# A change to a kernel

A Trainium2 kernel in raw Bass. Each change is traced through the code before it is run; then its result is given, and at the end why.

## The inputs

From the reference program:

~~~python
D_MODEL = 1024
BATCH = 1
SEQ = 512
DEPTH = 2
N_MIXERS = 2
N_A_LAYERS = (DEPTH + 1) // 2
N_B_LAYERS = DEPTH // 2
HG_EXPAND = 128
HG_HEADS = D_MODEL // HG_EXPAND
HG_KDIM = HG_EXPAND
HG_VDIM = D_MODEL // HG_HEADS
HG_CHUNK = 32
ATT_HEAD_DIM = 128
ATT_HEADS = D_MODEL // ATT_HEAD_DIM
DILATED_GROUPS = ((128, 1), (512, 4), (2048, 16))
N_GROUPS = len(DILATED_GROUPS)
ATT_QKV_COLS = N_GROUPS * 3 * ATT_HEADS * ATT_HEAD_DIM
ROPE_THETA = 500000.0
ROPE_DIM = ATT_HEAD_DIM // 4
D_FF = -(-(8 * D_MODEL) // (3 * 256)) * 256
NORM_EPS = 1e-6
ATT_HEADS_2 = 8
ATT_KV_HEADS = 2
ATT_HEAD_DIM_2 = 64
ATT_GROUP = ATT_HEADS_2 // ATT_KV_HEADS
WINDOW = 128
ATT_BLOCK = 128
ROPE_DIM_2 = ATT_HEAD_DIM_2 // 4
M_HEADS = 4
M_QK_DIM = 64
M_V_DIM = 128
M_CHUNK = 64
D_FF_2 = 4 * D_MODEL
EPS = 1e-6
ATT_Q_W = ATT_HEADS_2 * ATT_HEAD_DIM_2
ATT_KV_W = ATT_KV_HEADS * ATT_HEAD_DIM_2
M_QK_W = M_HEADS * M_QK_DIM
M_V_W = M_HEADS * M_V_DIM
D_IN = sum(IN_WIDTHS)
def setup_inputs(seed=0):
    out = dict(first_inputs(seed))
    for name, value in second_inputs(seed + 1).items():
        if name != "x":
            out[name + "_2"] = value
    return out
def setup_inputs(seed=0):
    import zlib
    import numpy as np
    out = dict(_drawn_inputs(seed))
    spreads = {}
    factors = {'norm_mix_2': 6.487,
     'att_q_norm_2': 8.0,
     'att_k_norm_2': 8.0,
     'att_sinks_2': 34.363,
     'm_head_norm_2': 8.0,
     'norm_ffn_2': 3.713}
    for name, (base, spread) in spreads.items():
        noise = np.random.default_rng([zlib.crc32(name.encode()), seed]).standard_normal(out[name].shape)
        drawn = base * np.exp(spread * noise) if base else spread * noise
        out[name] = jnp.asarray(drawn.astype(out[name].dtype))
    for name, factor in factors.items():
        out[name] = (out[name] * factor).astype(out[name].dtype)
    return out
~~~

## The kernel

This version passes the check below. Parts that the changes do not touch are left out, as marked.

~~~python
import concourse.bass as bass
import numpy as np
from concourse import mybir
from contextlib import ExitStack
F32 = mybir.dt.float32
F32R = mybir.dt.float32r
BF16 = mybir.dt.bfloat16
U16 = mybir.dt.uint16
I32 = mybir.dt.int32
ACT = mybir.ActivationFunctionType
ALU = mybir.AluOpType
AX = mybir.AxisListType.X
P = 128
S = 512
D = 1024
KT = D // P
TB = S // P
NEG = -1.0e30
EPS = 1e-6
HG_HEADS, HG_CHUNK = 8, 32
ATT_HEADS, GROUPS = 8, 3
ATT_SCALE = 128 ** -0.5
ROPE_THETA = 500000.0
FF1 = 2816
FF1_TILES = (12, 10)
SW_HEADS, SW_DIM = 8, 64
M_HEADS, M_CHUNK, M_DK = 4, 64, 64
FF2 = 4096
Z = {"q_a": 0, "k_a": 512, "v_a": 640, "q_m": 768, "k_m": 1024, "v_m": 1280, "o_m": 1792, "if": 2304, "gate": 2312}
ADA_BLOCKS = 12
ADA_FIRST = 4
def constants():
    r = np.arange(P)
    f = {}
    f["ident"] = np.eye(P)
    f["ones"] = np.ones((P, P))
    f["half"] = (r[:, None] // 64 == r[None, :] // 64)
    s, c = r[:, None], r[None, :]
    mask32 = (s // HG_CHUNK == c // HG_CHUNK) & (s <= c)
    inv = ROPE_THETA ** (-np.arange(0, 32, 2, dtype=np.float32) / np.float32(32))
    freq = np.zeros((P, 1), np.float32)
    freq[:32, 0] = np.tile(inv.astype(np.float32), 2)
    f["freq"] = freq
    sign = np.zeros((P, 1))
    sign[:16], sign[16:32] = -1, 1
    f["sign"] = sign
    q8 = np.zeros((P, 2))
    q8[:64, 0] = q8[64:, 1] = M_DK ** -0.5
    f["q8"] = q8
    first = {k: np.asarray(v, np.float32) for k, v in f.items()}
    g = {"mask32": mask32}
    inv2 = ROPE_THETA ** (-np.arange(0, 16, 2, dtype=np.float32) / np.float32(16))
    ang = np.arange(S, dtype=np.float32)[None, :] * inv2.astype(np.float32)[:, None]
    cos2, sin2 = np.ones((P, S)), np.zeros((P, S))
    for h in (0, 64):
        cos2[h:h + 8] = cos2[h + 8:h + 16] = np.cos(ang)
        sin2[h:h + 8], sin2[h + 8:h + 16] = -np.sin(ang), np.sin(ang)
    g["cos2"], g["sin2"] = cos2, sin2
    sel = []
    for kv in range(2):
        for half in range(2):
            m = np.zeros((P, P))
            m[kv * 64 + np.arange(64), half * 64 + np.arange(64)] = 1
            sel.append(m)
    g["selk"] = np.concatenate(sel, 1)
    sel4 = np.zeros((P, M_HEADS, P))
    for h in range(M_HEADS):
        sel4[h, h] = 1
    g["sel4"] = sel4.reshape(P, -1)
    second = {k: np.asarray(v, np.float32) for k, v in g.items()}
    q, k = r[:, None], r[None, :]
    n = lambda ok: np.where(ok, 0.0, NEG)
    off1, off2 = n((q - k) % 4 == 0), n((q - k) % 16 == 0)
    d1, d2 = n(((q - k) % 4 == 0) & (k <= q)), n(((q - k) % 16 == 0) & (k <= q))
    causal = n(k <= q)
    prev0 = n(k >= q)
    m = {"dil": np.concatenate([off1, off1, off1, d1, off2, off2, off2, d2, prev0, causal], 1)}
    prevw = n(k > q)
    full = np.full((P, P), NEG)
    m["sw"] = np.concatenate([full, causal, prevw, causal, prevw, causal, prevw, causal], 1)
    md = n((q // M_CHUNK == k // M_CHUNK) & (q <= k))
    m["ml"] = np.tile(md, (1, TB))
    m["identb"] = np.eye(P)
    masks = {k2: (np.ascontiguousarray(v, np.float32).view(np.uint32) >> 16).astype(np.uint16) for k2, v in m.items()}
    return first, second, masks
def pack(parts):
    at, where = 0, {}
    for k, v in parts.items():
        where[k] = (at, at + v.shape[1])
        at += v.shape[1]
    return np.ascontiguousarray(np.concatenate(list(parts.values()), 1)), where
class Counts:
    def __init__(self, eng):
        self.eng, self.seen, self.given = eng, {}, {}
    def take(self, sem, n=1):
        self.seen[sem] = self.seen.get(sem, 0) + n
        self.eng.wait_ge(sem, self.seen[sem])
    def skip(self, sem, n):
        self.seen[sem] = self.seen.get(sem, 0) + n
    def at(self, sem):
        return self.seen.get(sem, 0)
    def give(self, ins, sem, n=1):
        ins.then_inc(sem, n)
        self.given[sem] = self.given.get(sem, 0) + n
    def made(self, sem, n):
        self.given[sem] = self.given.get(sem, 0) + n
    def own(self, sem):
        self.eng.wait_ge(sem, self.given[sem])
def gemm_plan():
    plan, order = {}, []
    def add(name, blocks, ktiles, evictor):
        chunks = -(-ktiles // 4)
        order.append(name)
        plan[name] = dict(blocks=blocks, chunks=chunks, ktiles=ktiles, evictor=evictor)
    def ffn1(l):
        for half, n in enumerate(FF1_TILES):
            add(f"ffn_in{l}{half}", n // 2, KT, "dve")
            add(f"ffn_out{l}{half}", 2, n, "dve")
# ... lines 119 to 139 left out
    for name in order:
        g = plan[name]
        g.update(c0=c, t0=t, inner0=inner, mine=freed[g["evictor"]], other=freed["dve" if g["evictor"] == "act" else "act"])
        c += g["blocks"] * g["chunks"]
        inner += g["blocks"] * (g["chunks"] - 1)
        t += 4 * g["blocks"]
        freed[g["evictor"]] += 4 * g["blocks"]
    return plan, order, c
def build(nc, a, out, where1, where2, where3, stop=None):
    plan, order, n_chunks = gemm_plan()
    if stop is not None:
        order = order[:order.index(stop) + 1]
        n_chunks = plan[stop]["c0"] + plan[stop]["blocks"] * plan[stop]["chunks"]
    ctx = ExitStack()
    def sb(name, shape, dt=F32, stack=None):
        return (stack or ctx).enter_context(nc.sbuf_tensor(name, shape, dt))
    def sem(name):
        return ctx.enter_context(nc.semaphore(name))
    with ctx:
        hT = sb("hT", [P, KT, S])
        yT = sb("yT", [P, KT, S])
        u_hi, u_lo = sb("u_hi", [P, KT, S], F32R), sb("u_lo", [P, KT, S], F32R)
        raw = [sb(f"raw{i}", [P, 4, 512]) for i in range(2)]
        w_hi = [sb(f"w_hi{i}", [P, 4, 512], F32R) for i in range(2)]
        w_lo = [sb(f"w_lo{i}", [P, 4, 512], F32R) for i in range(2)]
        tmp = sb("tmp", [P, 8, S])
        con1 = sb("con1", [P, max(v[1] for v in where1.values())])
        cols_a, cols_b = sb("cols_a", [P, P]), sb("cols_b", [P, P])
        mod, mix, cond, lbc = sb("mod", [P, 96]), sb("mix", [P, 64]), sb("cond", [P, KT]), sb("lbc", [P, 3, KT])
        sinks, gbias, stat = sb("sinks", [P, 16]), sb("gbias", [4, 4]), sb("stat", [P, 24])
        rstd = sb("rstd", [P, 3, TB])
        with ExitStack() as room:
            masks = sb("masks", [P, max(v[1] for v in where3.values())], U16, room)
            cosT, sinT = sb("cosT", [P, S], F32, room), sb("sinT", [P, S], F32, room)
            sel4, selk = sb("sel4", [P, 512], F32, room), sb("selk", [P, 4, P], F32, room)
        ada_raw = sb("ada_raw", [P, 2, 4, 512])
        ada_room = ExitStack()
        acc, mask32 = sb("acc", [P, 512], F32, ada_room), sb("mask32_sb", [P, P], F32, ada_room)
        with ExitStack() as room:
            hg_q, hg_f, hg_g = (sb(n, [P, 8, S], F32, room) for n in ("hg_q", "hg_f", "hg_g"))
            hg_v = sb("hg_v", [P, TB, D], F32, room)
            decay = sb("decay", [P, HG_HEADS, S // HG_CHUNK], F32, room)
        with ExitStack() as room:
            hid_hi, hid_lo = (sb(n, [P, FF1_TILES[0], S], F32R, room) for n in ("hid_hi", "hid_lo"))
            silu_g, hid_f = (sb(n, [P, 2, S], F32, room) for n in ("silu_g", "hid_f"))
        ada_room.close()
        with ExitStack() as room:
            at_v = sb("at_v", [P, TB, GROUPS * D], F32, room)
            at_qk = sb("at_qk", [P, GROUPS, 4, S], F32, room)
        with ExitStack() as room:
            gate = sb("gate", [P, 16, S], F32, room)
            with ExitStack() as sub:
# ... lines 192 to 194 left out
                with ExitStack() as sub2:
                    z_q = sb("z_q", [P, 4, S], F32, sub2)
                    vpad = sb("vpad", [P, TB, 2, 2, P], F32, sub2)
                with ExitStack() as sub2:
                    m_state = sb("m_state", [P, 7, P + 1], F32, sub2)
            with ExitStack() as sub:
                mx_hi, mx_lo = (sb(n, [P, KT, S], F32R, sub) for n in ("mx_hi", "mx_lo"))
        with ExitStack() as room:
            ff_hi, ff_lo = (sb(n, [P, 16, S], F32R, room) for n in ("ff_hi", "ff_lo"))
            relu_f, sq_f = (sb(n, [P, 2, S], F32, room) for n in ("relu_f", "sq_f"))
        hg_state = yT[:, 0:4, :].rearrange("p a (b c) -> p (a b) c", c=P)
        z_k = yT[:, 4:5, :]
        tmpf = tmp.rearrange("p a s -> p (a s)")
        att_p, att_pt = tmpf[:, 0:1280], [tmpf[:, 1280:2560], tmpf[:, 2560:3840]]
        win_p, win_pt = tmpf[:, 2048:3072], [tmpf[:, 3072:4096], yT[:, 4:6, :].rearrange("p a s -> p (a s)")]
        row = [cosT[0:M_HEADS, :], tmp[0:M_HEADS, 5, :], sinT[0:M_HEADS, :], masks[0:M_HEADS, 0:2 * S].bitcast(F32)]
        mcol = mod[:, 0:80]
        z_qm = yT[:, 6:8, :]
        G = ctx.enter_context(nc.psum_tensor("G", [P, 4, 512], F32))
        X = ctx.enter_context(nc.psum_tensor("X", [P, 4, 512], F32))
        s_raw = [sem("raw_landed0"), sem("raw_landed1")]
        s_hi, s_lo = sem("w_hi_ready"), sem("w_lo_ready")
        s_inner, s_tile = sem("inner_chunk_used"), sem("tile_summed")
        s_free = {"act": sem("act_freed_tile"), "dve": sem("dve_freed_tile")}
        s_in, s_con, s_con2 = sem("inputs_landed"), sem("masks_landed"), sem("rope_tables_landed")
        s_ada, s_ada_first = [sem("ada_landed0"), sem("ada_landed1")], sem("first_ada_landed1")
        s_astep, s_asum, s_mod = sem("ada_product_added"), sem("ada_summed"), sem("mod_ready")
        s_dve, s_act = sem("dve_order"), sem("act_order")
        s_sq, s_sqd, s_std = sem("square_ready"), sem("square_summed"), sem("std_ready")
        s_diag, s_spread = sem("rstd_on_diagonal"), sem("rstd_spread")
        s_h, s_n, s_uhi, s_u = sem("h_tile_ready"), sem("normed_tile_ready"), sem("u_hi_ready"), sem("u_ready")
        s_silu, s_ff, s_fhi, s_fr = sem("silu_ready"), sem("hidden_ready"), sem("hidden_hi_ready"), sem("hidden_split")
        d2p, d2a = sem("dve_made_for_pe"), sem("dve_made_for_act")
# ... lines 228 to 242 left out
        x_view = flat(yT[:, :, :]).rearrange("p (b n) -> p b n", b=TB)
        Xf = flat(X[:, :, :])
        out_view = X[:, 2:4, :].rearrange("p b (i c) -> p (b i) c", c=256)
        banks, banksf = (X, G), (Xf, flat(G[:, :, :]))
        LBC, HNG, MHN = 104, 112, 120
        NMIX, NFFN, QN, KN = 64, 80, 96, 98
        A1, C1, A2, C2 = 0, 8, 16, 24
        blk = lambda j: slice(j * P, (j + 1) * P)
        PASSES = ((0, 0), (0, 1), (1, 0))
        def att_blocks(t):
            i = t % TB
            return 2 * (i + 1) + (2 if i else 1)
        def rolled(name):
            g = plan[name]
            return g["chunks"] % 2 == 0 and name not in ("hg_out", "z0", "z1", "at_v") and name != order[-1]
        def m_bank(c):
            return (2, c // 2) if c % 2 else (c // 6, c // 2 % 3)
        def decay_heads(name, b):
            first = {"hg_f": -2, "hg_v": 2, "hg_g": 6}[name] + 2 * b
            return range(first, first + 2) if 0 <= first < HG_HEADS else ()
        def with_ada(name, b):
            return name != "hg_out" or b == 1
        def blocks(eng, name, loop=True):
            if rolled(name) and loop:
                with eng.Fori(0, plan[name]["blocks"]) as b:
                    yield b
            else:
                yield from range(plan[name]["blocks"])
        def slot_of(name, b, s):
            g = plan[name]
            return (s if rolled(name) else b * g["chunks"] + s) % 2
        def half_count(name, b, s, ahead):
            g = plan[name]
            if rolled(name):
                return b * (g["chunks"] // 2) + (g["c0"] + s + ahead) // 2
            return (g["c0"] + b * g["chunks"] + s + ahead) // 2
        def source(name, s, b, k0, k1):
            rows = lambda w: w.rearrange("(t p) n -> p t n", p=P)[:, k0:k1, :]
            one = lambda w, n=512, off=0: [(0, rows(w)[:, :, bass.ds(b * 512 + off, n)])]
            if name in ("hg_q", "hg_f", "hg_v", "hg_g"):
                return one(a["hgrn_w_in"][0], off=D * ("hg_q", "hg_f", "hg_v", "hg_g").index(name))
            if name == "hg_out":
                return one(a["hgrn_w_out"][0])
            if name == "at_out":
                return one(a["attn_w_out"][0])
            if name == "at_v":
                return [(0, rows(a["attn_w_in"][0])[:, :, (b // 2) * 3 * D + 2 * D + (b % 2) * 512:][:, :, 0:512])]
            if name.startswith("at_qk"):
                w, p = rows(a["attn_w_in"][0]), int(name[-1])
                return [(256 * i, w[:, :, bass.ds(b * 3 * D + (i * D + p * 256), 256)]) for i in range(2)]
            if name.startswith("ffn_in"):
                l, base = int(name[-2]), int(name[-1]) * FF1_TILES[0] * P
                w = rows(a["ffn_w_in"][l])
                return [(256 * i, w[:, :, bass.ds(b * 256 + (i * FF1 + base), 256)]) for i in range(2)]
            if name.startswith("ffn_out"):
                return one(a["ffn_w_out"][int(name[-2])])
            if name.startswith("zg"):
                return one(a["w_in_2"][int(name[-1])], off=Z["gate"])
            if name.startswith("z"):
                return one(a["w_in_2"][int(name[-1])], n=512 if b < 4 else 264)
            if name.startswith("br"):
                w = a["w_att_branch_2" if b < 2 else "w_m_branch_2"][int(name[-1])]
                return [(0, rows(w)[:, :, (b % 2) * 512:(b % 2) * 512 + 512])]
            if name.startswith("mo"):
                return one(a["w_out_2"][int(name[-1])])
            if name.startswith("ff_in"):
                return one(a["w_ff1_2"][int(name[-2])], off=int(name[-1]) * 2048)
            return one(a["w_ff2_2"][int(name[-2])])
        def first_row_tile(name):
            if name.startswith("ffn_out"):
                return int(name[-1]) * FF1_TILES[0]
            return int(name[-1]) * 16 if name.startswith("ff_out") else 0
        block = ctx.enter_context(nc.Block())
        @block.sync
        def _(sp):
            def chunk(name, s, b):
                g = plan[name]
                nk, k0 = min(4, g["ktiles"] - 4 * s), first_row_tile(name) + 4 * s
                slot = slot_of(name, b, s)
                if name.startswith(("at_qk", "ffn_in")):
                    for col, src in source(name, s, b, k0, k0 + nk):
                        sp.dma_start(raw[slot][:, 0:nk, col:col + 256], src).then_inc(s_raw[slot], 16)
                else:
                    for i in range(2):
                        (_, src), = source(name, s, b, k0 + i * nk // 2, k0 + (i + 1) * nk // 2)
                        sp.dma_start(raw[slot][:, i * nk // 2:(i + 1) * nk // 2, 0:src.shape[-1]],
                                     src).then_inc(s_raw[slot], 16)
            small = [(con1[:, :], a["con1"]),
                     (mask32[:, :], a["con2"][:, where2["mask32"][0]:where2["mask32"][1]]),
# ... lines 332 to 342 left out
            for dst, src in small:
                sp.dma_start(dst, src).then_inc(s_in, 16)
            with nc.allow_non_contiguous_dma(reason="sixteen gate biases"):
                for l in range(2):
                    for i in range(2):
                        sp.dma_start(gbias[:, 2 * l + i:2 * l + i + 1],
                                     a["m_gate_bias_2"][l:l + 1, 4 * i:4 * i + 4].rearrange("o h -> h o")).then_inc(s_in, 16)
            sp.dma_start(x_view, a["x"][0].rearrange("(b p) n -> p b n", p=P)).then_inc(s_in, 16)
            for name in order:
                g = plan[name]
                if name == "at_v":
                    sp.wait_ge(s_mod, 2 * ADA_BLOCKS)
                    sp.dma_start(masks[:, :], a["masks"]).then_inc(s_con, 16)
                    sp.dma_start(sel4[:, :], a["con2"][:, where2["sel4"][0]:where2["sel4"][1]]).then_inc(s_con, 16)
                    sp.dma_start(flat(selk[:, :, :]), a["con2"][:, where2["selk"][0]:where2["selk"][1]]).then_inc(s_con, 16)
                    sp.dma_start(sinT[:, :].bitcast(I32), a["positions"][0].partition_broadcast(P)).then_inc(s_con, 16)
                if name in ("z0", "z1"):
                    if name == "z0":
                        sp.wait_ge(s_rope1, 1)
                    else:
                        sp.wait_ge(ms["decay"], M_HEADS)
                    sp.dma_start(cosT[:, :], a["con2"][:, where2["cos2"][0]:where2["cos2"][1]]).then_inc(s_con2, 16)
                    sp.dma_start(sinT[:, :], a["con2"][:, where2["sin2"][0]:where2["sin2"][1]]).then_inc(s_con2, 16)
                if name == order[0]:
                    for s in range(2):
                        chunk(name, s, 0)
                    w = a["ada_w"][0].rearrange("(s k p) n -> s p k n", p=P, k=4)
                    for b in range(ADA_FIRST):
                        if b:
                            sp.wait_ge(s_astep, 8 * b)
                        sp.dma_start(ada_raw[:, 1, :, :], w[1][:, :, 512 * b:512 * b + 512]).then_inc(s_ada_first, 16)
                    with sp.Fori(1, g["blocks"]) as b:
                        for s in range(2):
                            sp.wait_ge(s_lo, 2 * b + (s - 1))
                            chunk(name, s, b)
                    continue
                for b in blocks(sp, name):
                    for s in range(g["chunks"]):
                        sp.wait_ge(s_lo, b * g["chunks"] + (g["c0"] + s - 1))
                        chunk(name, s, b)
            sp.wait_ge(s_res, 8)
            sp.dma_start(out[0].rearrange("(b p) n -> p b n", p=P), x_view).then_inc(s_out, 16)
            sp.wait_ge(s_out, 16)
        @block.gpsimd
        def _(pool):
            for l in range(2):
                w = a["ada_w"][l].rearrange("(s k p) n -> s p k n", p=P, k=4)
                def load(b, slots=(0, 1)):
                    for s in slots:
                        if l or not isinstance(b, int) or b:
                            pool.wait_ge(s_astep, b * 8 + (8 * ADA_BLOCKS * l - 8 + 4 * (s + 1)))
                        pool.dma_start(ada_raw[:, s, :, :], w[s][:, :, bass.ds(b * 512, 512)]).then_inc(s_ada[s], 16)
                if l == 0:
                    for b in range(ADA_FIRST):
                        load(b, slots=(0,))
                with pool.Fori(0 if l else ADA_FIRST, ADA_BLOCKS) as b:
                    load(b)
        @block.scalar
        def _(act):
            n = Counts(act)
            sc = nc.scalar
            def split(name, b, s):
                g = plan[name]
                if isinstance(b, int) and g["c0"] + b * g["chunks"] + s + 2 >= n_chunks:
                    return
                slot = slot_of(name, b, s)
                act.wait_ge(s_raw[slot], half_count(name, b, s, 2) * 32 + 32)
                if s < g["chunks"] - 1:
                    act.wait_ge(s_inner, b * (g["chunks"] - 1) + (g["inner0"] + s + 1))
                else:
                    act.wait_ge(s_tile, b * 4 + (g["t0"] + 4))
                sc.copy(w_hi[slot][:, :, :], raw[slot][:, :, :]).then_inc(s_hi, 1)
            def linear(name, evict, after=None):
                g = plan[name]
                for b in blocks(act, name, loop=after is None):
                    for s in range(g["chunks"] - 1):
                        split(name, b, s)
                    evict(g, b)
                    split(name, b, g["chunks"] - 1)
                    if after:
                        after(b)
            def evicted(g, b, m, *instructions):
                act.wait_ge(s_tile, b * 4 + (g["t0"] + m + 1))
                for f in instructions[:-1]:
                    f()
                instructions[-1]().then_inc(s_free["act"], 1)
            def nothing(g, b):
                pass
            def squares(ready, src, ks, slots=2):
                for k in ks:
                    ready(k)
                    if k >= slots:
                        n.take(s_sqd)
                    n.give(sc.activation(tmp[:, k % slots, :], src[:, k, :], ACT.Square), s_sq)
            def deviation(slots):
                n.take(s_sqd, slots)
                n.give(sc.activation(rstd[:, 0, :], X[:, 0, 0:TB], ACT.Sqrt, bias=EPS, scale=1.0 / D), s_std)
            def norm(ready, src):
                squares(ready, src, range(KT))
                deviation(2)
            def norm_first_half(name, src):
                def f(b):
                    if b == 0:
                        sc.activation(rstd[:, 2, 0:1], ones[:, 0:1], ACT.Sqrt)
                        squares(freed_by_dve(name), src, range(4), slots=4)
                return f
            def norm_second_half(name, src):
                def f(g, b):
                    if b == 1:
                        squares(freed_by_dve(name), src, range(4, KT), slots=4)
                return f
            def to_u(scale, shift=None):
                for k in range(KT):
                    n.take(s_n)
                    if k >= 2:
                        n.take(s_u)
                    kw = dict(scale=scale(k), bias=0.0 if shift is None else shift(k))
                    sc.activation(tmp[:, 4 + k % 2, :], tmp[:, 2 + k % 2, :], ACT.Identity, **kw)
                    n.give(sc.activation(u_hi[:, k, :], tmp[:, 2 + k % 2, :], ACT.Identity, **kw), s_uhi)
                n.take(s_u, 2)
            def split_tiles(src, hi, s_done, ready=None):
                for k in range(KT):
                    if ready:
                        ready(k)
                    n.give(sc.copy(hi[:, k, :], src[:, k, :]), s_done)
            def freed_by_dve(name):
                g = plan[name]
                return lambda k: act.wait_ge(s_free["dve"], g["mine"] + k + 1)
# ... lines 471 to 473 left out
            for s in range(2):
                act.wait_ge(s_raw[s], 32)
                sc.copy(w_hi[s][:, :, :], raw[s][:, :, :]).then_inc(s_hi, 1)
            sc.sem_inc(s_free["act"], 4)
            def first_norm(l, q, ready, src):
                norm(ready, src)
                to_u(lambda k: mix[:, 32 * l + 16 * q + k:32 * l + 16 * q + k + 1],
                     lambda k: mod[:, 48 * l + 24 * q + k:48 * l + 24 * q + k + 1])
            def h_ready(k):
                n.take(s_h)
            def hgrn_sigmoids(name, b):
                for h in decay_heads(name, b):
                    if h == 0:
                        act.wait_ge(s_free["act"], plan["hg_f"]["mine"] + 8)
                    else:
                        n.take(d2a)
                    sc.activation(tmp[:, 0, :], hg_f[:, h, :], ACT.Sigmoid)
                    n.give(sc.activation(tmp[:, 1, :], hg_f[:, h, :], ACT.Sigmoid, scale=-1.0), a2d)
# ... lines 492 to 588 left out
            for name in order:
# ... lines 590 to 609 left out
                elif name.startswith("ffn_in"):
                    def gates(g, b):
                        for m in range(2):
                            act.wait_ge(s_tile, b * 4 + (g["t0"] + m + 1))
                            act.wait_ge(s_free["dve"], b * 4 + (g["mine"] - 1 + m))
                            sc.activation(silu_g[:, m, :], G[:, m, :], ACT.Silu).then_inc(s_silu, 1)
                        for m in range(2):
                            act.wait_ge(s_free["dve"], b * 4 + (g["mine"] + 3 + m))
                            sc.copy(hid_hi[:, b * 2 + m, :], hid_f[:, m, :]).then_inc(s_fhi, 1)
                    linear(name, gates)
                elif name.startswith("ffn_out"):
# ... lines 621 to 688 left out
                    def mixed_hi(g, b):
                        for k in range(4 * (b - 2), 4 * (b - 1)) if b >= 2 else ():
                            n.take(d2a)
                            n.give(sc.copy(mx_hi[:, k, :], gate[:, k, :]), s_uhi)
# ... lines 693 to 698 left out
                elif name.startswith("ff_in"):
                    gff = n.at(s_ff)
                    def relu2(g, b):
                        def hi(m):
                            act.wait_ge(s_ff, b * 4 + (gff + 2 + m + 1))
                            sc.copy(ff_hi[:, b * 4 + m, :], sq_f[:, m % 2, :]).then_inc(s_fhi, 1)
                        for m in range(4):
                            act.wait_ge(s_ff, b * 4 + (gff + m + 1))
                            evicted(g, b, m, lambda: sc.activation(relu_f[:, m % 2, :], G[:, m, :], ACT.Relu))
                            if m >= 1:
                                hi(m - 1)
                        hi(3)
                    linear(name, relu2)
                    n.skip(s_ff, 16)
                elif name.startswith("ff_out"):
                    linear(name, norm_second_half(name, hT) if name == "ff_out01" else nothing,
                           after=norm_first_half(name, hT) if name == "ff_out01" else None)
                    if name == "ff_out01":
                        deviation(4)
                        to_u(lambda k: cols_b[:, NMIX + 8 + k:NMIX + 8 + k + 1])
        @block.vector
        def _(dve):
            n = Counts(dve)
            v = nc.vector
            tt, ts, stt = v.tensor_tensor, v.tensor_scalar, v.scalar_tensor_tensor
            def link(ins):
                n.give(ins, s_dve)
                n.own(s_dve)
            def split(name, b, s):
                g = plan[name]
                if isinstance(b, int) and g["c0"] + b * g["chunks"] + s + 2 >= n_chunks:
                    return
                slot = slot_of(name, b, s)
                dve.wait_ge(s_hi, b * g["chunks"] + (g["c0"] + s + 3))
                tt(w_lo[slot][:, :, :], raw[slot][:, :, :], w_hi[slot][:, :, :].bitcast(F32), ALU.subtract).then_inc(s_lo, 1)
            def linear(name, evict, ada=None, after=None, hold_last=False):
                g = plan[name]
                for b in blocks(dve, name, loop=after is None):
                    for s in range(g["chunks"] - 1):
                        split(name, b, s)
                    if ada is not None and with_ada(name, b):
                        ada_products(b + ada)
                    evict(g, b)
                    if ada is not None and with_ada(name, b):
                        ada_add(b + ada)
                    if not hold_last or b < g["blocks"] - 1:
                        split(name, b, g["chunks"] - 1)
                    if after is not None:
                        after(b)
            def evicted(g, b, m, f):
                dve.wait_ge(s_tile, b * 4 + (g["t0"] + m + 1))
                f().then_inc(s_free["dve"], 1)
            def nothing(g, b):
                pass
# ... lines 753 to 768 left out
            def ada_add(i):
                dve.wait_ge(s_asum, i + 1)
                tt(mod[:, bass.ds(i * 4, 4)], X[:, 3, 0:4], cols_a[:, bass.ds(i * 4, 4)], ALU.add).then_inc(s_mod, 1)
            def norm_tail():
                n.take(s_std)
                link(v.reciprocal(rstd[:, 1, :], rstd[:, 0, :]))
                n.give(tt(tmp[:, 7, :].rearrange("p (j c) -> p j c", j=TB), ident.unsqueeze(1).broadcast_to([P, TB, P]),
                          rstd[:, 1, :].unsqueeze(2).broadcast_to([P, TB, P]), ALU.mult), s_diag)
                n.take(s_spread)
            def to_u(src):
                def lo(k):
                    n.take(s_uhi)
                    n.give(tt(u_lo[:, k, :], tmp[:, 4 + k % 2, :], u_hi[:, k, :].bitcast(F32), ALU.subtract), s_u)
                for k in range(KT):
                    n.give(tt(tmp[:, 2 + k % 2, :], src[:, k, :], X[:, 1, :], ALU.mult), s_n)
                    if k >= 1:
                        lo(k - 1)
                lo(KT - 1)
            def split_lo(src, hi, lo, s_done):
                for k in range(KT):
                    n.take(s_done)
                    n.give(tt(lo[:, k, :], src[:, k, :], hi[:, k, :].bitcast(F32), ALU.subtract), s_u)
# ... lines 791 to 803 left out
            def mixing(l, q):
                m0, c0, g0 = 48 * l + 24 * q, 32 * l + 16 * q, 32 * l + 16 * q
                stt(mix[:, c0:c0 + 8], mod[:, m0 + 8:m0 + 16], 1.0, cols_b[:, g0:g0 + 8], ALU.add, ALU.mult)
                return stt(mix[:, c0 + 8:c0 + 16], mod[:, m0 + 16:m0 + 24], 1.0, cols_b[:, g0 + 8:g0 + 16], ALU.add, ALU.mult)
# ... lines 808 to 824 left out
            for s in range(2):
                dve.wait_ge(s_hi, s + 1)
                tt(w_lo[s][:, :, :], raw[s][:, :, :], w_hi[s][:, :, :].bitcast(F32), ALU.subtract).then_inc(s_lo, 1)
            ada_add(0)
            for i in range(1, ADA_FIRST):
# ... lines 830 to 858 left out
                def k_end(h):
                    if h:
                        n.take(hs["k_end_transposed"])
                    n.give(tt(chunks(tmp[:, 0, :]), chunks(hg_f[:, h, :]),
                              decay[:, h, :].unsqueeze(2).broadcast_to([P, 16, HG_CHUNK]), ALU.mult), hs["k_end"])
# ... lines 864 to 908 left out
            def rope(x, rot, mask, parts, tiles):
                wide = lambda t: t[0:parts, :].unsqueeze(1).broadcast_to([parts, tiles, S])
                link(v.stream_shuffle(rot, x, mask))
                tt(rot, rot, wide(sinT), ALU.mult)
                link(tt(x, x, wide(cosT), ALU.mult))
                return tt(x, x, rot, ALU.add)
# ... lines 915 to 954 left out
            def window_attention(l):
                Pb = win_p.rearrange("p (i k) -> p i k", i=TB)
                for h in range(SW_HEADS):
                    sink = sinks[:, 8 * l + h:8 * l + h + 1]
                    n.take(p2d)
                    link(v.tensor_reduce(stat[:, 0:4], banksf[h % 2][:, 0:1024].rearrange("p (i k) -> p i k", i=TB), AX, ALU.max))
                    link(ts(stat[:, 4:8], stat[:, 0:4], SW_DIM ** -0.5, sink, ALU.mult, ALU.max))
                    n.give(ts(stat[:, 8:12], stat[:, 4:8], -1.0, None, ALU.mult), d2a)
                    n.take(a2d)
                    link(tt(stat[:, 20:24], stat[:, 12:16], stat[:, 16:20], ALU.add))
                    link(v.reciprocal(stat[:, 8:12], stat[:, 20:24]))
                    n.give(tt(Pb, Pb, stat[:, 8:12].unsqueeze(2).broadcast_to([P, TB, 256]), ALU.mult), d2p)
            def m_gates():
                R = row
# ... lines 969 to 996 left out
            def columns():
                n.take(ms["columns"])
                n.give(v.tensor_copy(mcol[:, :], X[:, 0, 0:80]), ms["columns_copied"])
            def mlstm(l):
                n.own(ms["columns_copied"])
                def q_alone(h):
                    n.give(ts(tmp[:, 1, :], z_qm[:, h // 2, :], q8[:, h % 2:h % 2 + 1], None, ALU.mult), ms["q_alone"])
                def k_end(h):
                    pr = h // 2
                    for j in range(TB):
                        ins = ts(tmp[:, 3, blk(j)], z_km[:, j, pr * P:(pr + 1) * P], mcol[:, 16 + 4 * j + h:17 + 4 * j + h], None, ALU.mult)
                    n.give(ins, ms["k_end"])
# ... lines 1009 to 1052 left out
            def copy_out(g, b):
                for m in range(4):
                    evicted(g, b, m, lambda: v.tensor_copy(yT[:, b * 4 + m, :], G[:, m, :]))
            def add_out(dst):
                def f(g, b):
                    for m in range(4):
                        evicted(g, b, m, lambda: tt(dst[:, b * 4 + m, :], dst[:, b * 4 + m, :], G[:, m, :], ALU.add))
                return f
            for name in order:
# ... lines 1062 to 1074 left out
                elif name.startswith("ffn_in"):
                    l, hf = int(name[-2]), int(name[-1])
                    fr, fhi, silu = n.at("fr"), n.at("fhi"), n.at("silu")
                    def product(g, b):
                        for m in range(2):
                            dve.wait_ge(s_silu, b * 2 + (silu + m + 1))
                            v.sem_inc(s_free["dve"], 1)
                        for m in range(2):
                            dve.wait_ge(s_fr, b * 2 + (fr + 2))
                            evicted(g, b, 2 + m, lambda: tt(hid_f[:, m, :], silu_g[:, m, :], G[:, 2 + m, :], ALU.mult))
                        for m in range(2):
                            dve.wait_ge(s_fhi, b * 2 + (fhi + m + 1))
                            dve.wait_ge(s_free["dve"], b * 4 + (g["mine"] + 3 + m))
                            tt(hid_lo[:, b * 2 + m, :], hid_f[:, m, :], hid_hi[:, b * 2 + m, :].bitcast(F32), ALU.subtract).then_inc(s_fr, 1)
                    linear(name, product, ada=(ADA_FIRST + 9 + 6 * hf) if l == 0 else None)
                    for q in ("fr", "fhi", "silu"):
# ... lines 1091 to 1107 left out
                elif name.startswith("at_qk"):
                    pair = int(name[-1])
                    def qk(g, b):
                        for m in range(4):
                            evicted(g, b, m, lambda: v.tensor_copy(at_qk[:, b, m, :], G[:, m, :]))
                    def rotate(b, heads=slice(None), room=tmp[0:32, 0:4, :]):
                        swap = [(i + 16) % 32 for i in range(32)]
                        pick = lambda t: t.rearrange("p (w h) s -> p w h s", h=2)[:, :, heads, :]
# ... lines 1116 to 1128 left out
                    def rotate_group(b):
                        for _ in rotate(b, slice(None) if b < 2 else slice(0, 1)):
                            pass
# ... lines 1132 to 1169 left out
                elif name.startswith("ff_in"):
                    fr, fhi = n.at("fr"), n.at("fhi")
                    gff = n.at("ff")
                    def square(g, b):
                        def lo(m):
                            dve.wait_ge(s_fhi, b * 4 + (fhi + m + 1))
                            tt(ff_lo[:, b * 4 + m, :], sq_f[:, m % 2, :], ff_hi[:, b * 4 + m, :].bitcast(F32), ALU.subtract).then_inc(s_fr, 1)
                        for m in range(4):
                            dve.wait_ge(s_free["act"], b * 4 + (g["mine"] + m + 1))
                            dve.wait_ge(s_fr, b * 4 + (fr + 2 + m - 1))
                            tt(sq_f[:, m % 2, :], relu_f[:, m % 2, :], relu_f[:, m % 2, :], ALU.mult).then_inc(s_ff, 1)
                            if m >= 1:
                                lo(m - 1)
                        lo(3)
# ... lines 1184 to 1190 left out
                        to_u(hT)
            for q in range(8):
                n.take(p2d)
                v.tensor_copy(x_view[:, q // 2, (q % 2) * 512:(q % 2) * 512 + 512], (G if q < 4 else X)[:, q % 4, :]).then_inc(s_res, 1)
        @block.tensor
        def _(pe):
            n = Counts(pe)
            mm, tr = nc.tensor.matmul, nc.tensor.transpose
            def linear(name, x_hi, x_lo, tiles=None, ada=None, x0=lambda b: 0, after=None, mid=None):
                g = plan[name]
                other = "dve" if g["evictor"] == "act" else "act"
                pe.wait_ge(s_free[other], g["other"])
                for b in blocks(pe, name, loop=after is None and mid is None):
                    for s in range(g["chunks"]):
                        slot = slot_of(name, b, s)
                        pe.wait_ge(s_lo, b * g["chunks"] + (g["c0"] + s + 1))
                        nk = min(4, g["ktiles"] - 4 * s)
                        w, xs = (w_hi[slot], w_lo[slot]), (x_hi, x_lo)
                        for m in range(4):
                            if s == 0:
                                pe.wait_ge(s_free[g["evictor"]], b * 4 + (g["mine"] + m - 3))
                            spec = tiles(b, m) if tiles else None
                            last_k = g["ktiles"] - 1
                            for part in (spec if isinstance(spec, list) else [None]):
                                for k in range(nk):
                                    kk = 4 * s + k
                                    if m == 0 and name in operand and part in (None, (spec or [0])[0]):
                                        split_done, base = operand[name]
                                        pe.wait_ge(split_done, base + x0(b) + kk + 1)
                                    for iw, ix in PASSES:
                                        first = kk == 0 and (iw, ix) == (0, 0) and (part is None or part is spec[0])
                                        last = kk == last_k and (iw, ix) == (1, 0)
                                        if part is None:
                                            c0, c1_ = spec or (m * P, m * P + P)
                                            ins = mm(G[0:c1_ - c0, m, :], w[iw][:, k, c0:c1_], xs[ix][:, x0(b) + kk, :],
                                                     start=first, stop=last, skip_group_check=True)
                                        else:
                                            tok, (c0, c1_), (o0, o1) = part
                                            ins = mm(G[:, m, o0:o1], xs[ix][:, kk, blk(tok)], w[iw][:, k, c0:c1_],
                                                     start=first, stop=last, skip_group_check=True)
                            if s == g["chunks"] - 1:
                                ins.then_inc(s_tile, 1)
                            elif m == 3:
                                ins.then_inc(s_inner, 1)
                        if mid is not None:
                            mid(b, s)
                    if ada is not None and with_ada(name, b):
                        ada_sum(b + ada)
                    if after is not None:
                        after(b)
            def ada_sum(i):
                pe.wait_ge(s_astep, i * 8 + 8)
                if not isinstance(i, int) or i > 0:
                    pe.wait_ge(s_mod, i)
                for q in range(4):
                    ins = mm(X[:, 3, q:q + 1], acc[:, blk(q)], ones[:, 0:1], start=True, stop=True, skip_group_check=True)
                ins.then_inc(s_asum, 1)
            def square_sums(ks, slots):
                for k in ks:
                    n.take(s_sq)
                    for j in range(TB):
                        ins = mm(X[:, 0, j:j + 1], tmp[:, k % slots, blk(j)], ones[:, 0:1],
                                 start=k == 0 and j == 0, stop=k == KT - 1, skip_group_check=True)
                    n.give(ins, s_sqd)
            def spread():
                n.take(s_diag)
                n.give(mm(X[:, 1, :], ones, tmp[:, 7, :], start=True, stop=True), s_spread)
            def norm():
                square_sums(range(KT), 2)
                spread()
            def norm_first_half(b, s):
                if b == 1 and s == 0:
                    square_sums(range(4), 4)
            def norm_second_half():
                square_sums(range(4, KT), 4)
                spread()
            def transposes(out_bank, src, count, sem_, dst0=0):
                for j in range(count):
                    ins = tr(out_bank[:, blk(dst0 + j)], src(j), ident)
                if sem_ is not None:
                    n.give(ins, sem_)
                return ins
# ... lines 1273 to 1284 left out
            def hgrn():
                pe.wait_ge(s_free["act"], plan["hg_g"]["mine"] + 8)
                for h in range(-1, HG_HEADS + 1):
                    if 0 <= h < HG_HEADS:
# ... lines 1289 to 1366 left out
            def window_attention(l):
                n.take(ms["columns_copied"])
                pe.wait_ge(s_free["act"], plan[f"zg{l}"]["mine"] + 16)
                for step in range(-1, 9):
                    if step >= 1:
# ... lines 1372 to 1375 left out
                    if h < SW_HEADS:
                        t, hf, kv = h // 2, h % 2, h // 4
                        kp = tmp[:, 2 * kv + hf, :]
                        B = banks[h % 2]
# ... lines 1380 to 1400 left out
            def gate_columns():
                n.take(ws["k_ready"])
                gi = z_if[:, 0, :]
                n.take(ms["rows_exp"])
                for j in range(TB):
                    mm(X[:, 0, 4 * j:4 * j + 4], gi[:, blk(j)], ident[0:4, 0:4], start=j == 0, stop=True, skip_group_check=True)
                    mm(X[:, 0, 16 + 4 * j:20 + 4 * j], row[1][:, blk(j)], ident[0:4, 0:4], start=False, stop=True, skip_group_check=True)
                    mm(X[:, 0, 64 + 4 * j:68 + 4 * j], row[3][:, blk(j)], ident[0:4, 0:4], start=False, stop=True, skip_group_check=True)
                for h in range(M_HEADS):
                    ins = mm(X[:, 0, 32 + 8 * h:40 + 8 * h], sel4[0:4, blk(h)], srow[:, 6, :], start=False, stop=True, skip_group_check=True)
                n.give(ins, ms["columns"])
# ... lines 1412 to 1457 left out
            def u_ready():
                operand[name] = (s_u, n.at(s_u))
                n.skip(s_u, KT)
            n.skip(s_fr, 2)
            fr = [0]
            def token_tiles(b, m):
                return [(m, (0, 512), (0, 512))]
            def z_tiles(b, m):
                if b == 1 and m == 1:
                    return [(j, (P, 2 * P), (j * P, (j + 1) * P)) for j in range(TB)]
                if b == 2:
                    return [(m, (0, 512), (0, 512))]
                if b == 3 and m < 2:
                    return [(2 * m + j, (0, 256), (256 * j, 256 * j + 256)) for j in range(2)]
                if b == 4 and m >= 2:
                    return (256 + 4 * (m - 2), 260 + 4 * (m - 2))
                return None
# ... lines 1475 to 1529 left out
            for e in ("act", "dve"):
                pe.wait_ge(s_free[e], sum(4 * plan[x]["blocks"] for x in order if plan[x]["evictor"] == e) + 4)
            for q in range(8):
                bank = (G if q < 4 else X)[:, q % 4, :]
                transposes(bank, lambda j: hT[:, 4 * (q % 2) + j, blk(q // 2)], 4, p2d)
    return plan
NAMES = ["x", "c", "positions", "ada_w", "ada_b", "norm_g", "hgrn_w_in", "hgrn_lower_bounds", "hgrn_norm_g",
# ... lines 1537 to 1539 left out
def make(nc, inputs, stop=None):
# ... lines 1541 to 1547 left out
    for k, v in arrays.items():
        aps[k[3:]] = nc.dram_tensor(k, v.shape, mybir.dt.from_np(v.dtype), kind="ExternalInput").ap()
    out = nc.dram_tensor("out", (1, S, D), F32, kind="ExternalOutput").ap()
    build(nc, aps, out, where1, where2, where3, stop)
    return arrays
def kernel(**inputs):
    import concourse.bacc as bacc
    from concourse.bass_utils import run_bass_kernel_spmd
    nc = bacc.Bacc("TRN2", target_bir_lowering=False, num_devices=1, dynamic_dma_scratch_size=4096)
    arrays = make(nc, inputs)
    r = run_bass_kernel_spmd(nc, [arrays], core_ids=[0])
    return r.results[0]["out"]
~~~

## The check

Each version is built for the chip and then run in the instruction-level simulator with its race detector on. The run must end, and the outputs must be finite and agree with the reference within bounds. A version can fail by a data race, a semaphore race, a deadlock, NaN or inf, wrong values, a read of memory that it has not written, or a refusal by the build. The simulator fills memory that was never written with NaN and refuses most reads of bytes that still belong to an earlier tile.

## Change 1, to the kernel above

~~~diff
--- before.py
+++ after.py
@@ -29,6 +29,7 @@
 Z = {"q_a": 0, "k_a": 512, "v_a": 640, "q_m": 768, "k_m": 1024, "v_m": 1280, "o_m": 1792, "if": 2304, "gate": 2312}
 ADA_BLOCKS = 12
 ADA_FIRST = 4
+SLOTS = 3
 def constants():
     r = np.arange(P)
     f = {}
@@ -159,9 +160,10 @@
         hT = sb("hT", [P, KT, S])
         yT = sb("yT", [P, KT, S])
         u_hi, u_lo = sb("u_hi", [P, KT, S], F32R), sb("u_lo", [P, KT, S], F32R)
-        raw = [sb(f"raw{i}", [P, 4, 512]) for i in range(2)]
-        w_hi = [sb(f"w_hi{i}", [P, 4, 512], F32R) for i in range(2)]
-        w_lo = [sb(f"w_lo{i}", [P, 4, 512], F32R) for i in range(2)]
+        w_hi = [sb(f"w_hi{i}", [P, 4, 512], F32R) for i in range(SLOTS)]
+        with ExitStack() as room:
+            raw = [sb(f"raw{i}", [P, 4, 512], F32, room) for i in range(SLOTS)]
+        w_lo = [sb(f"w_lo{i}", [P, 4, 512], F32R) for i in range(SLOTS)]
         tmp = sb("tmp", [P, 8, S])
         con1 = sb("con1", [P, max(v[1] for v in where1.values())])
         cols_a, cols_b = sb("cols_a", [P, P]), sb("cols_b", [P, P])
@@ -212,7 +214,7 @@
         z_qm = yT[:, 6:8, :]
         G = ctx.enter_context(nc.psum_tensor("G", [P, 4, 512], F32))
         X = ctx.enter_context(nc.psum_tensor("X", [P, 4, 512], F32))
-        s_raw = [sem("raw_landed0"), sem("raw_landed1")]
+        s_raw = [sem(f"raw_landed{i}") for i in range(SLOTS)]
         s_hi, s_lo = sem("w_hi_ready"), sem("w_lo_ready")
         s_inner, s_tile = sem("inner_chunk_used"), sem("tile_summed")
         s_free = {"act": sem("act_freed_tile"), "dve": sem("dve_freed_tile")}
@@ -252,9 +254,6 @@
         def att_blocks(t):
             i = t % TB
             return 2 * (i + 1) + (2 if i else 1)
-        def rolled(name):
-            g = plan[name]
-            return g["chunks"] % 2 == 0 and name not in ("hg_out", "z0", "z1", "at_v") and name != order[-1]
         def m_bank(c):
             return (2, c // 2) if c % 2 else (c // 6, c // 2 % 3)
         def decay_heads(name, b):
@@ -262,20 +261,22 @@
             return range(first, first + 2) if 0 <= first < HG_HEADS else ()
         def with_ada(name, b):
             return name != "hg_out" or b == 1
-        def blocks(eng, name, loop=True):
-            if rolled(name) and loop:
-                with eng.Fori(0, plan[name]["blocks"]) as b:
-                    yield b
-            else:
-                yield from range(plan[name]["blocks"])
+        def blocks(name):
+            return range(plan[name]["blocks"])
         def slot_of(name, b, s):
             g = plan[name]
-            return (s if rolled(name) else b * g["chunks"] + s) % 2
-        def half_count(name, b, s, ahead):
+            return (g["c0"] + b * g["chunks"] + s) % SLOTS
+        where_chunk = [(name, b, s) for name in order for b in range(plan[name]["blocks"]) for s in range(plan[name]["chunks"])]
+        def extent(c):
+            name, b, s = where_chunk[c]
+            return min(4, plan[name]["ktiles"] - 4 * s), 264 if name in ("z0", "z1") and b == 4 else 512
+        def wait_used(eng, c):
+            name, b, s = where_chunk[c]
             g = plan[name]
-            if rolled(name):
-                return b * (g["chunks"] // 2) + (g["c0"] + s + ahead) // 2
-            return (g["c0"] + b * g["chunks"] + s + ahead) // 2
+            if s < g["chunks"] - 1:
+                eng.wait_ge(s_inner, g["inner0"] + b * (g["chunks"] - 1) + s + 1)
+            else:
+                eng.wait_ge(s_tile, g["t0"] + 4 * b + 4)
         def source(name, s, b, k0, k1):
             rows = lambda w: w.rearrange("(t p) n -> p t n", p=P)[:, k0:k1, :]
             one = lambda w, n=512, off=0: [(0, rows(w)[:, :, bass.ds(b * 512 + off, n)])]
@@ -371,14 +372,14 @@
                         if b:
                             sp.wait_ge(s_astep, 8 * b)
                         sp.dma_start(ada_raw[:, 1, :, :], w[1][:, :, 512 * b:512 * b + 512]).then_inc(s_ada_first, 16)
-                    with sp.Fori(1, g["blocks"]) as b:
-                        for s in range(2):
-                            sp.wait_ge(s_lo, 2 * b + (s - 1))
-                            chunk(name, s, b)
-                    continue
-                for b in blocks(sp, name):
+                for b in blocks(name):
                     for s in range(g["chunks"]):
-                        sp.wait_ge(s_lo, b * g["chunks"] + (g["c0"] + s - 1))
+                        c = g["c0"] + b * g["chunks"] + s
+                        if c < SLOTS:
+                            if c >= 2:
+                                chunk(name, s, b)
+                            continue
+                        wait_used(sp, c - SLOTS)
                         chunk(name, s, b)
             sp.wait_ge(s_res, 8)
             sp.dma_start(out[0].rearrange("(b p) n -> p b n", p=P), x_view).then_inc(s_out, 16)
@@ -403,18 +404,16 @@
             sc = nc.scalar
             def split(name, b, s):
                 g = plan[name]
-                if isinstance(b, int) and g["c0"] + b * g["chunks"] + s + 2 >= n_chunks:
+                c = g["c0"] + b * g["chunks"] + s + 2
+                if c >= n_chunks:
                     return
-                slot = slot_of(name, b, s)
-                act.wait_ge(s_raw[slot], half_count(name, b, s, 2) * 32 + 32)
-                if s < g["chunks"] - 1:
-                    act.wait_ge(s_inner, b * (g["chunks"] - 1) + (g["inner0"] + s + 1))
-                else:
-                    act.wait_ge(s_tile, b * 4 + (g["t0"] + 4))
-                sc.copy(w_hi[slot][:, :, :], raw[slot][:, :, :]).then_inc(s_hi, 1)
+                slot = c % SLOTS
+                act.wait_ge(s_raw[slot], (c // SLOTS) * 32 + 32)
+                nk, w = extent(c)
+                sc.copy(w_hi[slot][:, 0:nk, 0:w], raw[slot][:, 0:nk, 0:w]).then_inc(s_hi, 1)
             def linear(name, evict, after=None):
                 g = plan[name]
-                for b in blocks(act, name, loop=after is None):
+                for b in blocks(name):
                     for s in range(g["chunks"] - 1):
                         split(name, b, s)
                     evict(g, b)
@@ -726,14 +725,16 @@
                 n.own(s_dve)
             def split(name, b, s):
                 g = plan[name]
-                if isinstance(b, int) and g["c0"] + b * g["chunks"] + s + 2 >= n_chunks:
+                c = g["c0"] + b * g["chunks"] + s + 2
+                if c >= n_chunks:
                     return
-                slot = slot_of(name, b, s)
-                dve.wait_ge(s_hi, b * g["chunks"] + (g["c0"] + s + 3))
-                tt(w_lo[slot][:, :, :], raw[slot][:, :, :], w_hi[slot][:, :, :].bitcast(F32), ALU.subtract).then_inc(s_lo, 1)
+                slot = c % SLOTS
+                dve.wait_ge(s_hi, c + 1)
+                nk, w = extent(c)
+                tt(w_lo[slot][:, 0:nk, 0:w], raw[slot][:, 0:nk, 0:w], w_hi[slot][:, 0:nk, 0:w].bitcast(F32), ALU.subtract).then_inc(s_lo, 1)
             def linear(name, evict, ada=None, after=None, hold_last=False):
                 g = plan[name]
-                for b in blocks(dve, name, loop=after is None):
+                for b in blocks(name):
                     for s in range(g["chunks"] - 1):
                         split(name, b, s)
                     if ada is not None and with_ada(name, b):
@@ -1200,7 +1201,7 @@
                 g = plan[name]
                 other = "dve" if g["evictor"] == "act" else "act"
                 pe.wait_ge(s_free[other], g["other"])
-                for b in blocks(pe, name, loop=after is None and mid is None):
+                for b in blocks(name):
                     for s in range(g["chunks"]):
                         slot = slot_of(name, b, s)
                         pe.wait_ge(s_lo, b * g["chunks"] + (g["c0"] + s + 1))
~~~

### Trace

1. The hunks, in order.
 - `SLOTS = 3` is added.
 - `w_hi` gets three tiles, `raw` gets three inside a `room` that closes, and `w_lo` gets three after it closes.
 - `s_raw` becomes three semaphores.
 - `rolled` goes.
 - `blocks` loses `Fori`, `slot_of` is taken modulo `SLOTS`, and `half_count` gives way to `where_chunk`, `extent` and `wait_used`.
 - SP's weight loop is unrolled. It waits on `s_inner`/`s_tile` instead of `s_lo`.
 - ACT `split` loses its `s_inner`/`s_tile` waits and copies only `0:nk, 0:w`.
 - DVE `split` takes the same extents.
 - The PE loop is unrolled.

2. SBUF placement. Each tile is 4*512*4 = 8192 bytes per partition. Before: 6 tiles, 48 KiB. After: three `w_hi`, then three `raw` freed and replaced by three `w_lo` of equal size, again 48 KiB. So `w_lo[i]` lies on `raw[i]`. The other rooms (`hg_q`, then `hid_hi`) already use tiles after their stack closes, so the form is known here. Space does not change.

3. Does the aliasing break the split? `tt(w_lo[slot][:, 0:nk, 0:w], raw[slot][...], w_hi[slot][...].bitcast(F32), ALU.subtract)` writes exactly the element it reads as in0. The Trainium skill warns of partially overlapping single-source operations in the two-port modes. This is a two-source fp32 `tensor_tensor`, which has no two-port mode, and the overlap is exact, so each element is read before its own result lands. ACT must have read `raw` first: `dve.wait_ge(s_hi, c + 1)`, and ACT increments `s_hi` on the copy of chunk c. The old value, `c0 + b*chunks + s + 3`, equals c + 1 too.

4. When may the DMA overwrite `raw[slot]`, which now holds live `w_lo`? SP runs `wait_used(sp, c - SLOTS)`.
 - c=0 and c=1 are loaded up front; c=2 (b=1, s=0) goes to the untouched slot 2 with no wait.
 - c=3 uses slot 0 and waits for chunk 0, that is `s_inner >= 1`.
 - c=4 uses slot 1 and waits for chunk 1, `s_tile >= 4`.
 - c=5 waits for chunk 2, `s_inner >= 2`.

 PE puts `s_inner` on the last matmul of m=3 for every chunk but a block's last, and `s_tile` on each of four tiles in the last. Thus `inner0 + b*(chunks-1) + s + 1` and `t0 + 4b + 4` are exact. The Trainium skill states that matmuls complete in program order, so the mark covers all reads of the slot.

5. Are the earlier reads by ACT and DVE covered as well? PE waited `s_lo >= c+1`, DVE waited `s_hi`, ACT's increment came with its copy. All three users of chunk c-3 precede SP's DMA by a chain of waits.

6. ACT lost its wait for PE on `w_hi[slot]`. It now waits `s_raw[slot] >= (c//3)*32 + 32`. Each chunk is two DMAs of 16: c=2 gives 32 on slot 2, c=3 gives 64 on slot 0, c=100 (slot 1, trip 33) gives 1088. The DMAs of one slot's next trip cannot start until PE has used the current one, so no later increments mix into a partial count. The landed value carries PE's finish of c-3, and that covers `w_hi[slot]`.

7. What else leaned on the removed waits? ACT used to know PE had finished chunk c at `split`; now it knows only c-1, and DVE likewise through `s_hi`. Which later writes hit something PE still reads in the last chunk?
 - `hid_hi` in `gates`: preceded by `act.wait_ge(s_tile, ...)` of the current GEMM, which PE reaches after `ffn_out`.
 - `ff_hi`: `hi(m-1)` follows `evicted`, which waits `s_tile`; `ff_lo` waits `s_fhi` after that.
 - `hid_lo`: DVE's own `evicted` waits `s_tile`.
 - `u_hi`, `u_lo` in `to_u`: `s_n` comes from DVE after `s_spread`, which PE gives after the earlier GEMM.
 - `squares` on `tmp` in `ff_out01`: ACT waits `s_free["dve"]`.

 Each has its own ordering. The writes in hgrn, attention, branch and mlstm are partly left out and are not guessed at.

8. Deadlock? At the position of chunk c-2 ACT once needed PE to finish c-2; it now needs a DMA that needs only c-3. Two-chunk GEMM, block b: `split` at s=0 needs chunk 2b-1 used, whose tiles need the eviction of block b-2, already done. One-chunk blocks: `evict(b)`, then c+2 needs c-1. The three-chunk `ffn_out` at s=0 needs the previous block's last chunk. SP's other waits (`s_mod` 24 before `at_v`, `s_rope1`, `ms["decay"]`, `s_astep`) keep their places. `s_mod` 24 is reached in `ffn_in01`: blocks 19 to 23, before the `ffn_out01` prefetch of `at_v`.

9. SP once waited on `s_lo`; do `cosT`, `sinT` or `masks` lose protection? The `masks` load waits `s_mod`, and the table loads wait `s_rope1` and `ms["decay"]`. PE's marks still imply `s_lo` one chunk further back, well inside the preceding GEMM. Nothing found.

10. Do the narrowed extents cover PE's reads? `ffn_out` with ktiles 10: chunk s=2 has nk 2, and PE loops `range(nk)` with the same formula. z block 4: w=264; m=0 and m=1 read columns 0 to 255, m=2 reads 256 to 259, m=3 reads 260 to 263. `zg0` is not in the tuple, so 512, as its source loads. Stale columns are no longer copied at all.

11. Unrolling: do bookkeeping counts inside formerly rolled bodies now double? `gates`, `relu2`, `product` and `square` use explicit `b*4 + ...` or `b*2 + ...` values and `then_inc`; integers give the same numbers. `ada_products` is partly left out, but startup already calls its family with integers. `where_chunk` follows `order`, so its index matches `c0`, and `c >= n_chunks` returns before `extent`.

12. Operand legality: ACT copy and DVE subtract are on SBUF tiles starting at partition 0 with 3-D slices. One more semaphore is taken.

13. Weighing. No fault emerged from the printed lines. The riskiest access is the DMA into `raw[slot]`, which is now also `w_lo[slot]` under PE; `wait_used(sp, c - SLOTS)` closes it. What remains uncertain is an ordering in an omitted block that leaned on ACT's former wait for PE. The forecast is that the version passes.

Verdict before the run: it passes the check (chance of passing: 82 in 100).

### Result

The version passed the check. It also gave the right result on a Trainium2 chip.

## Why change 1 passed

A near version read memory that it had not written, or went out of bounds:

~~~text
RuntimeError: Attempt to read data for sbuf tensor raw2 (id: 15) accessed memory that's potentially conflicting with
  - w_lo2 (line 156, 
~~~

From that version to this one:

~~~diff
--- before.py
+++ after.py
@@ -268,4 +268,7 @@
             return (g["c0"] + b * g["chunks"] + s) % SLOTS
         where_chunk = [(name, b, s) for name in order for b in range(plan[name]["blocks"]) for s in range(plan[name]["chunks"])]
+        def extent(c):
+            name, b, s = where_chunk[c]
+            return min(4, plan[name]["ktiles"] - 4 * s), 264 if name in ("z0", "z1") and b == 4 else 512
         def wait_used(eng, c):
             name, b, s = where_chunk[c]
@@ -407,5 +410,6 @@
                 slot = c % SLOTS
                 act.wait_ge(s_raw[slot], (c // SLOTS) * 32 + 32)
-                sc.copy(w_hi[slot][:, :, :], raw[slot][:, :, :]).then_inc(s_hi, 1)
+                nk, w = extent(c)
+                sc.copy(w_hi[slot][:, 0:nk, 0:w], raw[slot][:, 0:nk, 0:w]).then_inc(s_hi, 1)
             def linear(name, evict, after=None):
                 g = plan[name]
@@ -727,5 +731,6 @@
                 slot = c % SLOTS
                 dve.wait_ge(s_hi, c + 1)
-                tt(w_lo[slot][:, :, :], raw[slot][:, :, :], w_hi[slot][:, :, :].bitcast(F32), ALU.subtract).then_inc(s_lo, 1)
+                nk, w = extent(c)
+                tt(w_lo[slot][:, 0:nk, 0:w], raw[slot][:, 0:nk, 0:w], w_hi[slot][:, 0:nk, 0:w].bitcast(F32), ALU.subtract).then_inc(s_lo, 1)
             def linear(name, evict, ada=None, after=None, hold_last=False):
                 g = plan[name]
~~~

`raw[slot]` and `w_lo[slot]` now share bytes: the stack `room` closes before `w_lo` is allocated. After one use, the slot therefore holds the low parts of an earlier chunk. A later DMA reclaims only what it writes: `raw[slot][:, ..., 0:src.shape[-1]]` over `nk` rows.

A short chunk leaves the rest as `w_lo`. `ffn_out01` has 10 k-tiles, so its third chunk has `nk` = 2 of 4 rows. Block 4 of `z0` and `z1` loads 264 of 512 columns.

The near version read the whole slot with `raw[slot][:, :, :]`. Its message names exactly that pair, a read of `raw2` conflicting with `w_lo2`. The reader is likely the ACT copy, which comes before the DVE subtract. The message does not name the chunk; `ffn_out01` is likely, but the order of the plan is left out.

`extent(c)` limits both engines to `0:nk, 0:w`, the bytes the DMA wrote. The rule comes from the message and the stated check: most reads of bytes that still belong to another tile are refused.

In the kernel before the change the same full-slot read was harmless, because `raw` had its own bytes and held only older weights there.

The second risk is the DMA overwriting a live `w_lo`. `wait_used(sp, c - SLOTS)` closes it, and matmuls complete in program order.

The trace in hindsight. The forecast was right. Steps 4 to 6 close the refill of a slot, and their counts hold: chunk 5 waits for `s_inner >= 2`, chunk 100 for 1088.

Step 10 touches the place that broke the near version, but asks only whether the extents "cover PE's reads". It notes stale columns, not the two stale rows, and does not say that these bytes now belong to `w_lo`. Step 13 accordingly names the DMA refill as riskiest, and `extent` goes unnamed as the guard.

Step 8 places the prefetch of `at_v` in `ffn_out01`, which rests on left-out order lines. Step 7 leaves hgrn, attention, branch and mlstm open; the pass settles those for the simulator, and the chip result was right.

To carry over. When a change lays one buffer over another with reused slots, compare what each refill writes with what each reader reads, and look at the short last chunks: a full-slot read that was harmless before then reaches the other tile's bytes.
